# A change to a kernel

A Trainium2 kernel in Tile. Each change is traced through the code before it is run; then its result is given, and at the end why.

## The inputs

From the reference program:

~~~python
D_MODEL = 1024
BATCH = 1
SEQ = 256
DEPTH = 2
CTX_LEN = 256
GRID_W = 64
MLA_HEADS = 8
QK_NOPE_DIM = 64
QK_ROPE_DIM = 32
QK_HEAD_DIM = QK_NOPE_DIM + QK_ROPE_DIM
V_HEAD_DIM = 64
Q_LORA_RANK = 256
KV_LORA_RANK = 128
MLA_OUT = MLA_HEADS * V_HEAD_DIM
CONV_DIM = 512
CONV_K = 3
IN_SPLITS = [Q_LORA_RANK,
             Q_LORA_RANK + KV_LORA_RANK,
             Q_LORA_RANK + KV_LORA_RANK + QK_ROPE_DIM,
             Q_LORA_RANK + KV_LORA_RANK + QK_ROPE_DIM + CONV_DIM,
             Q_LORA_RANK + KV_LORA_RANK + QK_ROPE_DIM + 2 * CONV_DIM]
D_IN = Q_LORA_RANK + KV_LORA_RANK + QK_ROPE_DIM + 3 * CONV_DIM
KV_COL_START = Q_LORA_RANK
KV_COL_END = Q_LORA_RANK + KV_LORA_RANK + QK_ROPE_DIM
MIX_WIDTH = MLA_OUT + CONV_DIM
D_FF = 2816
N_MOD = 9
ROPE_BASE = 10000.0
EPS = 1e-6
Q_BLOCK = 128
ATTN_SCALE = 1.0 / math.sqrt(QK_HEAD_DIM)
DEPTH_2 = 1
D_MIX = D_MODEL
ML_HEADS = 4
ML_HEAD_DIM = 128
ML_WIDTH = ML_HEADS * ML_HEAD_DIM
HG_HEADS = 4
CONV_W = 3
def setup_inputs(seed=0):
    out = dict(first_inputs(seed))
    for name, value in second_inputs(seed + 1).items():
        if name != "x":
            out[name + "_2"] = value
    return out
def setup_inputs(seed=0):
    import zlib
    import numpy as np
    out = dict(_drawn_inputs(seed))
    spreads = {}
    factors = {'ctx': 3.245,
     'b_ada': 3.037,
     'q_norm_w': 8.0,
     'kv_norm_w': 8.0,
     'norm1_w_2': 2.976,
     'mlstm_norm_w_2': 14.704,
     'hgrn_lb_logits_2': 8.0,
     'hgrn_norm_w_2': 3.113,
     'norm2_w_2': 6.541}
    for name, (base, spread) in spreads.items():
        noise = np.random.default_rng([zlib.crc32(name.encode()), seed]).standard_normal(out[name].shape)
        drawn = base * np.exp(spread * noise) if base else spread * noise
        out[name] = __import__('jax').numpy.asarray(drawn.astype(out[name].dtype))
    for name, factor in factors.items():
        out[name] = (out[name] * factor).astype(out[name].dtype)
    return out
~~~

## The kernel

This version passes the check below. Parts that the changes do not touch are left out, as marked.

~~~python
import math
from collections import deque
from contextlib import ExitStack
import numpy as np
import concourse.bass as bass
import concourse.tile as tile
from concourse import mybir
F32 = mybir.dt.float32
F32R = mybir.dt.float32r
I32 = mybir.dt.int32
U8 = mybir.dt.uint8
AF = mybir.ActivationFunctionType
# ... lines 13 to 15 left out
P = 128
T = 256
D = 1024
KD = 8
FF = 2816
NF = 22
# ... lines 22 to 25 left out
CHUNKS = [(0, 6), (6, 12), (12, 18), (18, 22)]
CTX = slice(0, T)
LAT = slice(T, 2 * T)
ALL = slice(0, 2 * T)
BOTH = [(CTX, 0), (LAT, 1)]
# ... lines 31 to 36 stand in the diff
    def __init__(self):
        self.cols, self.at, self.n = [], {}, 0
    def add(self, name, a):
        a = np.ascontiguousarray(a, np.float32)
        assert a.shape[0] == P
        self.at[name] = (self.n, a.shape[1])
        self.cols.append(a)
        self.n += a.shape[1]
    def array(self):
        return np.concatenate(self.cols, axis=1)
def _ktiles(w):
    K, M = w.shape
# ... lines 49 to 57 stand in the diff
    ar = (t // 64).astype(np.float32)[None, :] * inv[:, None]
    ac = (t % 64).astype(np.float32)[None, :] * inv[:, None]
    cos = np.concatenate([np.cos(ar), np.cos(ar), np.cos(ac), np.cos(ac)], axis=0)
    sin = np.concatenate([-np.sin(ar), np.sin(ar), -np.sin(ac), np.sin(ac)], axis=0)
    return cos.astype(np.float32), sin.astype(np.float32)
_SWAP = np.concatenate([np.arange(8, 16), np.arange(0, 8), np.arange(24, 32), np.arange(16, 24)])
def _layout(a):
    a = {k: np.asarray(v) for k, v in a.items()}
    out = {}
    out["xT"] = np.ascontiguousarray(
        np.concatenate([a["ctx"][0], a["x"][0]], axis=0).T.reshape(KD, P, 2 * T))
    out["c2T"] = np.ascontiguousarray(a["ctx_2"][0].T.reshape(KD, P, T))
    pk = _Pack()
    out["cc"] = np.concatenate([np.stack([_fm(a["c_ctx"]), _fm(a["c"][0])], axis=2).reshape(P, 16),
                                np.stack([_fm(a["c_ctx_2"]), _fm(a["c_2"][0])], axis=2).reshape(P, 16)], axis=1)
    pk.add("ident", np.eye(P, dtype=np.float32))
    pk.add("norm_w", _fm(a["norm_w"]))
    pk.add("b_ada", _fm(a["b_ada"]))
# ... lines 76 to 81 left out
    rope = np.zeros((P, T), np.float32)
# ... lines 83 to 85 left out
    pk.add("b_mod", _fm(a["b_mod_2"]))
    pk.add("norm1_w", _fm(a["norm1_w_2"]))
    pk.add("norm2_w", _fm(a["norm2_w_2"]))
    pk.add("final2_w", _fm(a["final_norm_w_2"]))
    gb = a["mlstm_gate_b_2"][0].reshape(4, 4)
    pk.add("gate_b", np.concatenate([np.tile(gb[i], 8) for i in (0, 2, 1, 3)])[:, None])
    pk.add("mconv", _fm(a["mlstm_conv_w_2"]))
    pk.add("mnorm", _fm(a["mlstm_norm_w_2"]))
    pk.add("hnorm", _fm(a["hgrn_norm_w_2"]))
    pk.add("fconv", _fm(a["ffn_conv_w_2"]))
    s, t = np.arange(P)[:, None], np.arange(P)[None, :]
    pk.add("tri", np.concatenate([np.where(s > t, BIG, 0.0), np.where(s < t, BIG, 0.0)], axis=1))
    out["pk"] = pk.array()
# ... lines 99 to 105 stand in the diff
            out[f"wfo{n}{i}"] = _ktiles(a[f"w_ffn{n}_out"][i])
        w = a["w_in"][i]
        kpe = w[:, 384:416]
        w = np.concatenate([w[:, 256:384], kpe, kpe, kpe, kpe[:, _SWAP], w[:, :256], w[:, 416:]], axis=1)
        out[f"win{i}"] = _ktiles(w)
        u = a["w_uq"][i].reshape(256, 8, 96)
        u = np.concatenate([u, u[:, :, 64:][:, :, _SWAP]], axis=2).reshape(256, 1024)
        out[f"wuq{i}"] = np.ascontiguousarray(u.reshape(2, P, 2, 4, P).transpose(2, 1, 3, 0, 4))
        kv = a["w_ukv"][i].reshape(128, 8, 128)
        out[f"wukv{i}"] = np.ascontiguousarray(
            np.concatenate([kv[:, :, :64].reshape(128, 512), kv[:, :, 64:].reshape(128, 512)], axis=1))
# ... lines 117 to 123 stand in the diff
    h = w[:, 2064:]
    out["w2"] = _ktiles(np.concatenate(
        [g, h[:, :512], h[:, 512:1536], w[:, 512:1024], w[:, :512], w[:, 1536:2048], h[:, 2048:]], axis=1))
    out["w2v"] = np.stack([_moving(h[:, 1536:2048]), _moving(w[:, 1024:1536])])
    out["wo2"] = _ktiles(a["w_out_2"][0])
    w = a["w_up_2"][0]
    out["wup"] = np.stack([_ktiles(w[:, :FF]), _ktiles(w[:, FF:])], axis=1)
    out["wdn"] = _ktiles(a["w_down_2"][0])
    return out, pk.at
class Trunk:
    def __init__(self, ctx, tc, aps, at):
        self.tc, self.nc, self.a, self.at = tc, tc.nc, aps, at
        pool = lambda name, bufs, **k: ctx.enter_context(tc.tile_pool(name=name, bufs=bufs, **k))
        self.cp = pool("cp", 1)
        self.xp = pool("xp", 8)
        self.ap = pool("ap", 21)
        self.wr = pool("wr", 5)
        self.ws = pool("ws", 4)
        self.tmp = pool("tmp", 8)
# ... lines 143 to 149 stand in the diff
        self.ones = self.cp.tile([P, T], F32, name="ones")
# ... lines 151 to 157 stand in the diff
        nc.sync.dma_start(out=self.pk[:, :n], in_=self.a["pk"][:, :n])
        self.ident = self.col("ident", 0, P)
        return lambda: nc.sync.dma_start(out=self.pk[:, n:], in_=self.a["pk"][:, n:])
    def col(self, name, i=0, n=1):
        o, _ = self.at[name]
        return self.pk[:, o + i:o + i + n]
    def ps(self, tag="B"):
        return self.pp.tile([P, 512], F32, tag=tag, name="ps", bufs={"A": 4, "B": 2, "O": 1}[tag])
    def next_ps(self):
        self.turn += 1
        return "OAB"[self.turn % 3]
    def slot(self, shape, dt=F32, name="a", tag="a"):
        return self.ap.tile([P] + list(shape), dt, tag=tag, name=name, **({"bufs": 4} if tag == "e" else {}))
    def pair(self, tag="a"):
        return self.slot([2, 512], F32R, "pr", tag)
    def tb(self, n=512, name="tb"):
        return self.tmp.tile([P, n], F32, tag="t", name=name)
    def ub(self, name="ub"):
        return self.tmp.tile([P, 512], F32, tag="u", name=name, bufs=2)
    def sm(self, n, name="sm"):
        return self.small.tile([P, n], F32, tag="s", name=name)
    def acc(self):
        return self.accp.tile([P, 512], F32, tag="acc", name="acc")
    def raw(self, src, shape, tag="wr"):
        t = (self.wr if tag == "wr" else self.ap).tile([P] + list(shape), F32, tag=tag, name="wr")
        self.nc.sync.dma_start(out=t, in_=src)
        return t
    def weight(self, src, a, b, pool=False):
        return self.split_w(self.raw(src, [a, b]), a, b, pool)
    def split_w(self, raw, a, b, pool=False, tag="ws"):
        nc = self.nc
        w = (self.ws if tag == "ws" else self.ap).tile([P, 2, a, b], F32R, tag=tag, name="ws")
        nc.scalar.copy(w[:, 0], raw)
        (nc.gpsimd if pool else nc.vector).tensor_tensor(out=w[:, 1], in0=raw, in1=w[:, 0], op=ALU.subtract)
# ... lines 192 to 197 left out
        mm(ps, sh, mh, start=start, stop=False)
        mm(ps, sh, ml, start=False, stop=False)
        mm(ps, sl, mh, start=False, stop=stop)
    def proj(self, h, w, sl, tag="B", hsl=None):
        ps = self.ps(tag)
# ... lines 203 to 207 left out
    def proj_n(self, h, ws, sls, tags):
        pss = [self.ps(t) for t in tags]
        n = len(h)
        for sl in sls:
            for k0, k1 in ((0, n - 5), (n - 5, n)):
                order = [(k, i) for k in range(k0, k1) for i in range(len(ws))]
                for k, i in order if k0 == 0 else sorted(order, key=lambda o: o[1]):
# ... lines 215 to 217 left out
        return pss
    def silu_c(self, name):
        nc = self.nc
        c32 = self.cp.tile([P, 2 * KD + 30], F32, name="c32_" + name)
        nc.vector.memset(c32, 0.0)
# ... lines 223 to 233 stand in the diff
            ps = box["ps"]
            for k, wt in zip((k0, k0 + 1), wts):
                for j in range(4):
                    nc.tensor.matmul(ps[32 * j:32 * j + 32], c32[:, 2 * k:2 * k + 32], wt[:, j, :],
                                     start=k == 0, stop=k == KD - 1)
            if k0 < KD - 2:
                return
# ... lines 241 to 249 stand in the diff
        while self.done < n and self.queue:
            self.done += 1
            load, piece = self.queue.popleft()
            piece(self.loaded.popleft() if self.loaded else load("wr"))
# ... lines 254 to 290 stand in the diff
            nc.scalar.activation(acc[:, sl], src[:, sl], AF.Square, scale=w)
        else:
            sq = self.tb(512, "sq")
            nc.scalar.activation(sq[:, sl], src[:, sl], AF.Square, scale=w)
            (nc.gpsimd if pool else nc.vector).tensor_tensor(out=acc[:, sl], in0=acc[:, sl], in1=sq[:, sl],
                                                             op=ALU.add)
    def rsqrt_small(self, ms, n):
# ... lines 298 to 303 left out
        for _ in range(3):
# ... lines 305 to 308 left out
    def rsmall(self, acc, n, sl):
        nc = self.nc
        c0, c1 = sl.start // P, sl.stop // P
        nt = c1 - c0
        ps = self.ps("A")
        for c in range(c0, c1):
            nc.tensor.matmul(ps[:, c - c0:c - c0 + 1], acc[:, c * P:c * P + P], self.ones[:, 0:1],
# ... lines 316 to 319 left out
    def spread(self, r, nt, sl):
        nc = self.nc
        dg = self.tb(512, "dg")
        nc.vector.tensor_tensor(out=dg[:, :nt * P].rearrange("p (c t) -> p c t", t=P),
                                in0=self.ident.unsqueeze(1).to_broadcast([P, nt, P]),
                                in1=r.unsqueeze(2).to_broadcast([P, nt, P]), op=ALU.mult)
        pr = self.ps("A")
        nc.tensor.matmul(pr[:, sl], self.ones[:, 0:P], dg[:, :nt * P], start=True, stop=True)
        return pr
    def rstat(self, acc, n, sl):
        return self.spread(self.rsmall(acc, n, sl), (sl.stop - sl.start) // P, sl)
    def modulate(self, h, x, r, A, sh, k, sl, s):
# ... lines 332 to 335 left out
        nc.scalar.activation(h[k][:, 0, sl], t[:, sl], AF.Identity, bias=sh[:, k, s:s + 1])
        nc.vector.scalar_tensor_tensor(out=h[k][:, 1, sl], in0=t[:, sl], scalar=sh[:, k, s:s + 1],
                                       in1=h[k][:, 0, sl], op0=ALU.add, op1=ALU.subtract)
    def norms(self, x, A, sh, streams, each=None, bg=0, pre=None):
        acc = self.acc()
        if len(streams) > 1:
            self.ahead(bg)
        h, todo = [], []
        for i, (sl, s) in enumerate(streams):
            for m in range(KD):
                if each:
                    each(m, sl, s)
                self.sumsq(acc, x[m], sl, m == 0, pool=len(streams) > 1)
                if pre and i == len(streams) - 1 and m == 3:
                    self.pre = [self.weight(src, KD, P) for src in pre]
                    self.ahead(bg)
                if todo:
                    h.append(self.pair())
                    todo.pop(0)()
            r = self.rstat(acc, D, sl)
            todo = [lambda k=k, r=r, sl=sl, s=s: self.modulate(h, x, r, A, sh, k, sl, s) for k in range(KD)]
            if i == len(streams) - 1:
                self.bg(bg)
        for f in todo:
            if len(h) < KD:
                h.append(self.pair())
            f()
        return h
    def residual(self, ps, x, gate, m, streams):
        for sl, s in streams:
            self.nc.vector.scalar_tensor_tensor(out=x[m][:, sl], in0=ps[:, sl], scalar=gate[:, m, s:s + 1],
                                                in1=x[m][:, sl], op0=ALU.mult, op1=ALU.add)
    def down_group(self, src, k0, nk, m0, nm, pool=False):
        return self.split_w(self.raw_group(src, k0, nk, m0, nm), nm * nk, P, pool)
    def raw_group(self, src, k0, nk, m0, nm):
        raw = self.wr.tile([P, nm * nk, P], F32, tag="wr", name="wr")
        self.nc.sync.dma_start(out=raw.rearrange("p (m k) c -> p m k c", k=nk),
                               in_=src[m0:m0 + nm, :, k0:k0 + nk, :].rearrange("m p k c -> p m k c"))
        return raw
    def down(self, x, acts, w, j, m, sl, gate, streams, tag=None, hsl=None):
        ps = self.proj(acts, w[:, :, j:j + len(acts), :], sl, tag or self.next_ps(), hsl)
        self.residual(ps, x, gate, m, streams)
    def tail(self, x, acts, src, k0, gate, hsl=None, pool=False):
        nk = len(acts)
        nm = KD // nk
        ws = []
        for g in range(nk):
            if 2 * g < nk:
                w = self.down_group(src, k0, nk, nm * g, nm, pool)
                ws += [w[:, :, nk * i:nk * i + nk] for i in range(nm)]
            else:
                raw = self.raw_group(src, k0, nk, nm * g, nm)
                for i in range(0, nm, 4 // nk):
                    w = self.split_w(raw[:, nk * i:nk * i + 4], 4, P, pool, "a")
# ... lines 390 to 396 stand in the diff
                n = ups(f)
                up(f, acts[f - c0:f - c0 + n])
# ... lines 399 to 415 stand in the diff
            n = len(out)
            ws = self.pre if f == 0 else [self.weight(wi[f, u], KD, P) for u in range(2)]
            if f == 0 and self.begun:
                pss, self.begun = self.begun, None
                for ps, w in zip(pss, ws):
                    for k in range(4, KD):
                        self.mm3(ps, w[:, 0, k, :], w[:, 1, k, :], h[k][:, 0], h[k][:, 1], False, k == KD - 1)
            else:
                pss = self.proj_n(h, ws, [s[0] for s in streams] if f == 0 else [sl],
                                  ["A", "A", "B", "B"] if n == 2 else ["AAB"[f % 3]] * 2)
            for i, a in enumerate(out):
                sg = self.tb(512, "sg")
                nc.scalar.activation(sg[:, sl], pss[2 * i][:, sl], AF.Silu)
                nc.vector.tensor_tensor(out=sg[:, sl], in0=sg[:, sl], in1=pss[2 * i + 1][:, sl], op=ALU.mult)
                self.split(sg[:, sl], a, sl)
        return self.ffn(x, sl, lambda f: 2 if f == 0 else 1, up, wo, gate, streams, bg)
    def small_norm(self, src, n, nw, sl):
        nc = self.nc
        acc = self.acc()
        for i, s in enumerate(src):
            self.sumsq(acc, s, sl, i == 0)
        r = self.rstat(acc, n, sl)
        out = []
        for i, s in enumerate(src):
# ... lines 440 to 444 left out
            out.append(pr)
        return out
    def rope(self, ps, out):
        nc = self.nc
        rp = self.col("rope", 0, T)
        t = self.tb(512, "rp")
# ... lines 451 to 457 stand in the diff
        streams = BOTH if full else ONLY_LAT
        W = lambda j: self.weight(win[j], KD, P)
        conv = []
        cw = self.col("conv_w", 12 * li, 12)
        s0 = 0 if full else 1
        v3 = lambda t: t.rearrange("p (s t) -> p s t", t=T)[:, s0:]
        def conv_tile(j):
            gc = self.proj(h, W(8 + j), osl)
            u = self.ub("cu")
# ... lines 467 to 469 left out
            y = self.ub("cy")
# ... lines 471 to 473 left out
            for tap, o, i in ((0, slice(1, T), slice(0, T - 1)), (2, slice(0, T - 1), slice(1, T))):
                nc.vector.scalar_tensor_tensor(out=v3(y)[:, :, o], in0=v3(u)[:, :, i],
                                               scalar=cw[:, 4 * tap + j:4 * tap + j + 1], in1=v3(y)[:, :, o],
                                               op0=ALU.mult, op1=ALU.add)
            yield
            gb = self.proj(h, W(4 + j), osl)
            nc.vector.tensor_tensor(out=y[:, osl], in0=y[:, osl], in1=gb[:, osl], op=ALU.mult)
# ... lines 481 to 487 stand in the diff
                yield from conv_tile(j)
            for g in range(4):
                w = self.down_group(wo, 4, 4, 2 * g, 2)
# ... lines 491 to 497 stand in the diff
                next(fill, None)
        lat = self.slot([2, 512], name="lat", tag="e")
        lat2 = self.slot([2, 512], name="lat2", tag="e")
        ws = self.pre
        if full:
# ... lines 503 to 510 left out
        for i, cq in enumerate(cqs):
            nc.scalar.copy(lat2[:, i, osl], cq[:, osl])
        step()
        kvn, = self.small_norm([lat[:, 0]], 128, self.col("kv_norm_w", li, 1), ALL)
        cqn = self.small_norm([lat2[:, 0], lat2[:, 1]], 256, self.col("q_norm_w", 2 * li, 2), osl)
        step()
        wkv = self.weight(self.a[f"wukv{li}"].rearrange("p (k m) -> p k m", m=512), 2, 512)
        kt, qt, vt = [], [], []
        for j in range(4):
            ps = self.ps("A")
            jj = slice(P * j, P * j + P)
            self.mm3(ps, wkv[:, 0, 0, jj], wkv[:, 1, 0, jj], kvn[:, 0], kvn[:, 1], True, True)
            k2 = self.slot([2, 512], name="kt")
            for o in range(2):
                nc.scalar.copy(k2[0:64, o], ps[64 * o:64 * o + 64])
                nc.gpsimd.tensor_copy(k2[64:96, o], krot[64:96])
                kt.append(k2[:, o])
        step()
        for j in range(4):
            ps = self.ps("A")
            jj = slice(P * j, P * j + P)
# ... lines 532 to 535 left out
            vt.append(v2[:, j % 2])
        for hd in range(HEADS):
            if hd % 4 == 0:
                wq = self.weight(self.a[f"wuq{li}"][hd // 4].rearrange("p h k m -> p (h k) m"), KD, P)
# ... lines 540 to 546 left out
            qt.append(q)
        att, pos = [], {}
        units = [(pr, tq) for pr in range(4) for tq in range(0 if full else 2, 4)]
        def weights(pr, tq):
            n = (2 if tq < 2 else 4) * P
            pes = []
            for hd in (2 * pr, 2 * pr + 1):
                S = self.ps("A")
# ... lines 555 to 560 left out
                nc.scalar.activation(pe[:, :n], S[:, :n], AF.Exp, bias=st[:, 1:2], scale=ATTN_SCALE,
# ... lines 562 to 565 left out
                pes.append(pe)
            return pes
        def apply(pr, tq, pes):
# ... lines 569 to 574 left out
            for o, pe in enumerate(pes):
                pt = self.ps("A")
# ... lines 577 to 583 left out
                pts.append(s)
# ... lines 585 to 594 left out
            att.append(a)
        pes = weights(*units[0])
        for i, u in enumerate(units):
            step(1 if full else 2)
# ... lines 599 to 602 left out
        for g in range(2):
            w = self.down_group(wo, 0, 2, 4 * g, 4)
            for i in range(4):
                self.down(x, att[:2], w, 2 * i, 4 * g + i, osl, gate, streams)
        return self.tail(x, att[2:], wo, 2, gate)
    def start(self):
# ... lines 609 to 611 left out
        for m in range(KD):
            t = self.xp.tile([P, 512], F32, tag="x", name="x")
            nc.sync.dma_start(out=t, in_=self.a["xT"][m])
            x.append(t)
# ... lines 616 to 619 left out
    def first_vector(self, half, v, tag):
        nc = self.nc
        mod, A = self.mod[0], self.A[0]
        fs = slice(4 * half, 4 * half + 4)
        ps = self.pp.tile([P, 256], F32, tag="G", name="pg", bufs=1) if tag == "G" else self.ps(tag)
        for q in range(4):
            wt = self.raw(self.a["wstart"][half, v, q].rearrange("p k j n -> p (k j) n"), [8, P], "a")
            for k in range(2):
                for j in range(4):
                    nc.tensor.matmul(ps[32 * j:32 * j + 32, :P], self.c32[:, 4 * q + 2 * k:4 * q + 2 * k + 32],
                                     wt[:, 4 * k + j], start=q + k == 0, stop=q + k == 4)
        tr = self.tmp.tile([P, 256], F32, tag="g", name="gtr", bufs=1)
        nc.vector.transpose(out=tr[:, :P], in_=ps[:, :P])
        tr = tr[:, :P].rearrange("p (f i) -> p f i", i=32)
        nc.vector.tensor_tensor(
            out=mod[:, v, fs], in0=tr[:, :, 0:2],
            in1=self.col("b_ada", 8 * v + 4 * half, 4).unsqueeze(2).to_broadcast([P, 4, 2]), op=ALU.add)
        if v:
            self.gain(A[:, 0, fs], mod[:, 1, fs], self.col("norm_w", 4 * half, 4))
    def first_norm(self, x):
        acc = self.acc()
        self.first_vector(0, 1, "G")
        self.first_vector(0, 0, "O")
        for m in range(KD):
            self.sumsq(acc, x[m], ALL, m == 0)
        r = self.rstat(acc, D, ALL)
        wi = self.a["wfi10"]
        self.pre = [self.weight(wi[f, u], KD, P) for f in range(2) for u in range(2)]
        h = [self.pair() for _ in range(KD)]
        def half(k0):
            for k in range(k0, k0 + 4):
                for sl, s in BOTH:
                    self.modulate(h, x, r, self.A[0][:, 0], self.mod[0][:, 0], k, sl, s)
        half(0)
        self.begun = [self.ps(t) for t in "AABB"]
        for k in range(4):
            for i, (ps, w) in enumerate(zip(self.begun, self.pre)):
                if (k, i) == (2, 0):
                    self.first_vector(1, 1, "G")
# ... lines 659 to 661 left out
        half(4)
        return h
    def layers(self):
        nc = self.nc
        x, h = self.start()
# ... lines 667 to 683 stand in the diff
            self.sumsq(acc, x[k], CTX, k == 0)
        rc = self.sm(2, "rc")
        nc.vector.tensor_copy(rc, self.rsmall(acc, D, CTX))
        return x, each, rc
    def lower_bound(self):
        nc = self.nc
        l0, l1 = self.col("lb", 0, 8), self.col("lb", 8, 8)
        c1 = self.cp.tile([P, 8], F32, name="c1")
# ... lines 692 to 699 left out
        nc.vector.tensor_tensor(out=c1, in0=e1, in1=mx, op=ALU.mult)
        nc.vector.tensor_scalar(out=c1, in0=c1, scalar1=1.0 - 2.0 ** -23, scalar2=0.5, op0=ALU.min, op1=ALU.mult)
        self.c1 = c1
    def dwconv(self, y, ps, name, stride, j, lat, ctx=None):
        nc = self.nc
        w = lambda dy, dx: self.col(name, (3 * (dy + 1) + dx + 1) * stride + j)
        sl = slice(ctx.start if ctx else lat.start, lat.stop)
        nc.scalar.activation(y[:, sl], ps[:, sl], AF.Identity, scale=w(0, 0))
        v = lambda t: t[:, lat].rearrange("p (r c) -> p r c", c=64)
        cut = lambda d, n: (slice(max(0, -d), n - max(0, d)), slice(max(0, d), n - max(0, -d)))
        for dy in (0, -1, 1):
            for dx in (0, -1, 1):
                if dy == 0 and dx == 0:
                    continue
# ... lines 714 to 725 left out
    def head_out(self, ss, ht, gates, nw, out):
# ... lines 727 to 732 left out
        for hd in range(4):
            pt = self.ps("A")
# ... lines 735 to 741 left out
            nc.scalar.activation(out[hd][:, 0], g, AF.Copy, scale=nwh[:, hd:hd + 1])
            nc.vector.scalar_tensor_tensor(out=out[hd][:, 1], in0=g, scalar=nwh[:, hd:hd + 1],
                                           in1=out[hd][:, 0], op0=ALU.mult, op1=ALU.subtract)
    def block2(self, x, each, rc):
        nc = self.nc
        tt, stt, ts = nc.vector.tensor_tensor, nc.vector.scalar_tensor_tensor, nc.vector.tensor_scalar
        mm, act = nc.tensor.matmul, nc.scalar.activation
        self.lower_bound()
# ... lines 750 to 757 stand in the diff
        acc, acc2 = self.acc(), self.acc()
        fw = self.col("final_w", 0, 8)
        for m in range(KD):
            each(m, LAT, 1)
            self.sumsq(acc, x[m], LAT, m == 0)
            self.sumsq(acc2, x[m], LAT, m == 0, fw[:, m:m + 1], pool=True)
# ... lines 764 to 770 stand in the diff
        for i, a_ in enumerate((acc, acc2)):
            for c in range(2):
                mm(ps[:, 2 * i + c:2 * i + c + 1], a_[:, T + c * P:T + c * P + P], self.ones[:, 0:1],
                   start=True, stop=True)
        ms = self.sm(4, "ms")
        ts(out=ms, in0=ps[:, 0:4], scalar1=1.0 / D, scalar2=None, op0=ALU.mult)
        ts(out=ms[:, 0:2], in0=ms[:, 0:2], scalar1=EPS, scalar2=None, op0=ALU.add)
# ... lines 778 to 780 left out
        tt(out=dg.rearrange("p (c t) -> p c t", t=P), in0=self.ident.unsqueeze(1).to_broadcast([P, 4, P]),
           in1=rr.unsqueeze(2).to_broadcast([P, 4, P]), op=ALU.mult)
        pr = self.ps("A")
        mm(pr, self.ones[:, 0:P], dg, start=True, stop=True)
        for k in range(KD):
            t = self.tb(512, "nt")
            stt(out=t[:, LAT], in0=x[k][:, LAT], scalar=fA[:, k, 1:2], in1=pr[:, LAT], op0=ALU.mult, op1=ALU.mult)
            act(h[k][:, 0, LAT], t[:, LAT], AF.Identity, bias=mod[:, 0, k, 1:2])
            stt(out=h[k][:, 1, LAT], in0=t[:, LAT], scalar=mod[:, 0, k, 1:2], in1=h[k][:, 0, LAT],
                op0=ALU.add, op1=ALU.subtract)
        for k in range(KD):
            stt(out=x[k][:, LAT], in0=x[k][:, LAT], scalar=fw[:, k:k + 1], in1=pr[:, CTX], op0=ALU.mult, op1=ALU.mult)
        b2 = Block2(self, x)
        first = self.proj_n(h, ws, [CTX, LAT], "AABB")
        b2.gates(first[0])
        for i in range(8):
            b2.z(first[i + 1] if i < 3 else self.proj(h, W(5 + i), ALL), i // 4, i % 4)
# ... lines 798 to 804 left out
        W = lambda j, pool=False: self.weight(self.a["w2"][j], KD, P, pool)
        def values(which):
            pv = []
            def part(q):
# ... lines 809 to 811 left out
                for kk in range(2):
                    hk = h[2 * q + kk]
                    for j in range(4):
                        jj = slice(j * P, j * P + P)
# ... lines 816 to 820 left out
        mk = [lambda hd=hd: b2.mk_(self.proj(h, W(13 + hd, True), ALL, "A"), hd) for hd in range(4)]
        mq = [lambda hd=hd: b2.mq_(self.proj(h, W(17 + hd), LAT, "A"), hd) for hd in range(4)]
        mo = [lambda hd=hd: b2.mo_(self.proj(h, W(21 + hd), LAT, "A"), hd) for hd in range(4)]
        hg = [lambda hd=hd: b2.hg_(self.proj(h, W(25 + hd), LAT, "A"), hd) for hd in range(4)]
        lv = [lambda i=i: b2.level(i) for i in range(9)]
# ... lines 826 to 833 stand in the diff
        def out_h(g):
            w = self.down_group(wo2, 4, 4, 2 * g, 2)
            for i in range(2):
                self.down(x, b2.mix[4:], w, 4 * i, 2 * g + i, LAT, mod[:, 2], ONLY_LAT, "A", hl)
# ... lines 838 to 844 left out
        mo[1]()
        b2.finish_h()
        b2.mlstm1(2)
        mo[2]()
# ... lines 849 to 866 stand in the diff
            if n == 2:
                pss = self.proj_n(h, ws, [LAT], "AABB")
            else:
                pss = [self.proj(h, w, LAT, "AAB"[f % 3]) for w in ws]
            for i, a in enumerate(out):
                ys = []
                for gu in range(2):
                    y = self.tb(512, "y")
                    self.dwconv(y, pss[2 * i + gu], "fconv", 44, 22 * gu + f + i, LAT)
                    ys.append(y[:, LAT])
                act(ys[0], ys[0], AF.Silu)
                tt(out=ys[0], in0=ys[0], in1=ys[1], op=ALU.mult)
                self.split(ys[0], a, LAT)
        each = self.ffn(x, LAT, lambda f: 2 if f == 0 else 1, up, self.a["wdn"], mod[:, 5], ONLY_LAT, pool=8)
        acc = self.acc()
        for m in range(KD):
            each(m, LAT, 1)
            self.sumsq(acc, x[m], LAT, m == 0)
        r = self.rstat(acc, D, LAT)
        fw = self.col("final2_w", 0, 8)
        for m in range(KD):
# ... lines 888 to 892 left out
class Block2:
    def __init__(self, t, x):
        self.t, self.nc, self.c1 = t, t.nc, t.c1
        self.mh, self.hh = [u[:, CTX] for u in x[:4]], [u[:, CTX] for u in x[4:]]
        self.ssm, self.ssh = (t.cp.tile([P, 8], F32, name=n) for n in ("ssm", "ssh"))
        self.hq = t.slot([4, T], name="hq")
        self.kc, self.kl, self.bc, self.bl = ([None, None] for _ in range(4))
# ... lines 900 to 902 left out
    def gates(self, pg):
# ... lines 904 to 906 left out
        gb = t.col("gate_b")
        H, F, B = slice(0, 64), slice(0, 32), slice(32, 64)
        gi, gf = t.slot([2, 512], name="gi"), t.slot([2, 512], name="gf")
        ig, bs, lf, l2 = gi[:, 0], gi[:, 1], gf[:, 0], gf[:, 1]
        act(ig[H], pg[0:64], AF.Identity, bias=gb[0:64])
        act(lf[H], pg[64:128], AF.Identity, bias=gb[64:128])
        act(l2[H], lf[H], AF.Abs)
        act(l2[H], l2[H], AF.Tanh, scale=0.5)
        act(l2[H], l2[H], AF.Ln, scale=0.5, bias=0.5)
# ... lines 916 to 918 left out
        for src, dst, op in ((lf, bs, ALU.add), (a, mx, ALU.max)):
            if op == ALU.max:
                tt(out=a[H], in0=ig[H], in1=bs[H], op=ALU.subtract)
            for r, parts in ((F, [(src[F, CTX], dst[F, CTX], dst[F, T - 1:T]), (src[F, LAT], dst[F, LAT], None)]),
                             (B, [(rv(src, CTX), rv(dst, CTX), dst[B, 0:1]), (rv(src, LAT), rv(dst, LAT), None)])):
                init = 0.0
                for s, o, nxt in parts:
                    if op == ALU.max:
                        scan(out=o, data0=s, data1=s, initial=init, op0=op, op1=op)
                    else:
                        scan(out=o, data0=t.ones[r, :T], data1=s, initial=init, op0=ALU.mult, op1=op)
# ... lines 930 to 934 left out
        pc = t.ps("A")
# ... lines 936 to 942 left out
        act(self.cols[:, 256:], pc[:, 256:384], AF.Exp, scale=-1.0)
    def twice_silu(self, out, src):
        th = self.t.tb(512, "th")[:, :src.shape[-1]]
        self.nc.scalar.activation(th, src, AF.Tanh, scale=0.5)
# ... lines 947 to 949 left out
    def z(self, ps, d, hd):
        t, nc = self.t, self.nc
        if hd == 0:
            self.kc[d], self.kl[d] = t.slot([4, T], name="kc"), t.slot([4, T], name="kl")
            self.nc1 = t.sm(4, "nc1")
            nc.vector.tensor_scalar(out=self.nc1, in0=self.c1[:, 4 * d:4 * d + 4], scalar1=-1.0, scalar2=None,
                                    op0=ALU.mult)
        th = t.tb(512, "th")
        nc.scalar.activation(th, ps, AF.Tanh, scale=0.5)
# ... lines 959 to 970 left out
    def ctx(self, d):
        t, nc = self.t, self.nc
        ek, eq = t.slot([4, T], name="ek", tag="e"), t.slot([4, T], name="eq", tag="e")
        last = T - 1 if d == 0 else 0
        for hd in range(4):
            nc.scalar.activation(ek[:, hd], self.bc[d][:, hd], AF.Exp, scale=-1.0,
                                 bias=self.bc[d][:, hd, last:last + 1])
# ... lines 978 to 986 left out
            ps = t.ps("A")
# ... lines 988 to 1024 left out
        for half in range(2):
            ps = t.ps("A")
# ... lines 1027 to 1055 left out
        po = t.ps("A")
# ... lines 1057 to 1091 left out
    def mlstm1(self, hd):
# ... lines 1093 to 1096 left out
        S = [t.ps("A"), t.ps("A")]
# ... lines 1098 to 1102 left out
        for d in range(2):
            row = 32 * d + hd
# ... lines 1105 to 1121 left out
            for s in range(2):
                cs = slice(0, T) if s == fs else slice(s * P, s * P + P)
# ... lines 1124 to 1126 left out
    def mlstm2(self, hd):
        t, nc = self.t, self.nc
        tt, stt, ts = nc.vector.tensor_tensor, nc.vector.scalar_tensor_tensor, nc.vector.tensor_scalar
# ... lines 1130 to 1140 left out
        for q in range(2):
            for d in range(2):
                row = 32 * d + hd
# ... lines 1144 to 1159 left out
        for _ in range(4):
# ... lines 1161 to 1177 left out
    arrays, at = _layout(inputs)
# ... lines 1179 to 1189 left out
~~~

## The check

Each version is built for the chip and then run in the instruction-level simulator with its race detector on. The run must end, and the outputs must be finite and agree with the reference within bounds. A version can fail by a data race, a semaphore race, a deadlock, NaN or inf, wrong values, a read of memory that it has not written, or a refusal by the build. The simulator fills memory that was never written with NaN and refuses most reads of bytes that still belong to an earlier tile. Tile gives a tile its slot at its first write; tiles of one tag take their slots in the order in which the code first writes them, while other ready work may be reordered; a deadlock over slots is found when the kernel is built.

## Change 1, to the kernel above

~~~diff
--- before.py
+++ after.py
@@ -31,6 +31,9 @@
 ONLY_LAT = [(LAT, 1)]
 ONLY_CTX = [(CTX, 0)]
 BIG = 1e30
+PE_VECS = [(0, 2), (0, 7), (0, 8), (1, 4), (2, 1), (2, 2), (2, 3), (2, 4), (2, 5)]
+DVE_VECS = [(0, 3, 2), (0, 4, 2), (0, 5, 2), (0, 6, 2), (1, 0, 2), (1, 1, 2), (1, 2, 2), (1, 3, 2),
+            (1, 5, 1), (1, 6, 1), (1, 7, 1), (1, 8, 1), (2, 0, 2)]
 def _fm(v):
     return np.moveaxis(np.asarray(v).reshape(-1, P), 1, 0)
 class _Pack:
@@ -49,9 +52,11 @@
     return np.ascontiguousarray(w.reshape(K // P, P, M // P, P).transpose(2, 1, 0, 3))
 def _moving(w):
     return np.ascontiguousarray(w.reshape(4, 2, P, 512).transpose(0, 2, 1, 3))
-def _gemv(w, nv):
-    w = w.reshape(8, P, nv, 8, 4, 32)
-    return np.ascontiguousarray(w.transpose(2, 0, 1, 4, 3, 5))
+def _gemv(w):
+    return w.reshape(8, P, 8, 4, 32).transpose(0, 1, 3, 2, 4)
+def _gemv_rows(w, rows):
+    w = w.reshape(8, P, 2, 4, 4, 32)
+    return w.transpose(*((2, 0) if rows == 2 else (0, 2)), 1, 4, 3, 5).reshape(8, 2, P, 512)
 def _rope_tables():
     t = np.arange(T)
     inv = (10000.0 ** (-np.arange(0, 16, 2, dtype=np.float64) / 16)).astype(np.float32)
@@ -99,7 +104,6 @@
     lev = [((s ^ t) >= h) & ((s ^ t) < 2 * h) for h in (32, 16, 8, 4, 2, 1)] + [s == t]
     out["msk"] = np.ascontiguousarray(np.stack(lev, axis=1).astype(np.float32))
     for i in range(2):
-        out[f"wada{i}"] = _gemv(a["w_ada"][i], 9)
         for n in (1, 2):
             w = a[f"w_ffn{n}_in"][i]
             out[f"wfi{n}{i}"] = np.stack([_ktiles(w[:, :FF]), _ktiles(w[:, FF:])], axis=1)
@@ -117,7 +121,9 @@
         out[f"wo{i}"] = _ktiles(a["w_out"][i])
     w = a["w_ada"][0][:, :2 * D].reshape(4, 2, P, 2, 2, 4, 4, 32)
     out["wstart"] = np.ascontiguousarray(w.transpose(4, 3, 0, 2, 1, 6, 5, 7)).reshape(2, 2, 4, P, 2, 4, P)
-    out["wmod"] = _gemv(a["w_mod_2"][0], 6)
+    vec = lambda li, v: (a["w_ada"][li] if li < 2 else a["w_mod_2"][0])[:, v * D:v * D + D]
+    out["wvp"] = np.stack([_gemv(vec(li, v)) for li, v in PE_VECS])
+    out["wvd"] = np.stack([_gemv_rows(vec(li, v), rows) for li, v, rows in DVE_VECS])
     w = a["w_in_2"][0]
     g = w[:, 2048:2064].reshape(D, 4, 4)
     g = np.concatenate([np.tile(g[:, i], (1, 8)) for i in (0, 2, 1, 3)], axis=1)
@@ -143,7 +149,7 @@
         self.accp = pool("accp", 2)
         self.small = pool("small", 24)
         self.pp = pool("pp", 4, space=PSUM)
-        self.turn, self.done = 0, 8
+        self.turn, self.done, self.done2 = 0, 0, 0
         nc = self.nc
         self.cc = self.cp.tile([P, 32], F32, name="cc")
         nc.sync.dma_start(out=self.cc, in_=aps["cc"])
@@ -151,7 +157,7 @@
         nc.vector.memset(self.ones, 1.0)
         self.pk = self.cp.tile([P, aps["pk"].shape[1]], F32, name="pk")
         self.msk = self.cp.tile([P, 7, P], U8, name="msk")
-        self.queue, self.loaded = deque(), deque()
+        self.queue, self.loaded, self.queue2, self.loaded2 = deque(), deque(), deque(), deque()
     def constants(self):
         nc = self.nc
         n = self.at["lb"][0]
@@ -223,11 +229,11 @@
         o = 16 * (name == "c2")
         nc.scalar.activation(c32[:, :2 * KD], self.cc[:, o:o + 16], AF.Silu)
         return c32
-    def modvec(self, c32, w, v, bias, out, then=None):
+    def modvec(self, c32, w, bias, out, then):
         nc = self.nc
         box = {}
         def load(k0, tag):
-            return [self.raw(w[v, k].rearrange("p j f i -> p j (f i)"), [4, 256], tag) for k in (k0, k0 + 1)]
+            return [self.raw(w[k].rearrange("p j f i -> p j (f i)"), [4, 256], tag) for k in (k0, k0 + 1)]
         def piece(k0, wts):
             if k0 == 0:
                 box["ps"] = self.pp.tile([P, 256], F32, tag="G", name="pg", bufs=1)
@@ -241,9 +247,9 @@
             tr = self.tmp.tile([P, 256], F32, tag="g", name="gtr", bufs=1)
             nc.vector.transpose(out=tr, in_=ps)
             nc.vector.tensor_tensor(
-                out=out, in0=tr.rearrange("p (f i) -> p f i", i=32)[:, :, 0:2], in1=bias().unsqueeze(2).to_broadcast([P, 8, 2]), op=ALU.add)
-            if then:
-                then()
+                out=out, in0=tr.rearrange("p (f i) -> p f i", i=32)[:, :, 0:2],
+                in1=bias().unsqueeze(2).to_broadcast([P, 8, 2]), op=ALU.add)
+            then()
         for k in range(0, KD, 2):
             self.queue.append((lambda tag, k=k: load(k, tag), lambda wts, k=k: piece(k, wts)))
     def bg(self, n):
@@ -254,37 +260,88 @@
     def ahead(self, n):
         for load, _ in list(self.queue)[len(self.loaded):max(n - self.done, 0)]:
             self.loaded.append(load("a"))
+    def modvec2(self, c32, w, rows, bias, out, then):
+        nc = self.nc
+        box = {}
+        def load(i):
+            ts = [self.ub("gw") for _ in range(2)]
+            for j, t in enumerate(ts):
+                nc.sync.dma_start(out=t, in_=w[i, j])
+            return ts
+        def piece(i, wts):
+            i0 = i % 4 if rows == 2 else i
+            if i0 == 0:
+                box["acc"] = [self.acc() for _ in range(2)]
+            for j, wt in enumerate(wts):
+                for a, k, row in ([(0, 2 * i0 + j, 0), (1, 2 * i0 + j, 1)] if rows == 2 else [(j, i, 1)]):
+                    acc, c = box["acc"][a], c32[:, 2 * k + row:2 * k + row + 1]
+                    if k == 0:
+                        nc.vector.tensor_scalar(out=acc, in0=wt, scalar1=c, scalar2=None, op0=ALU.mult)
+                    else:
+                        nc.vector.scalar_tensor_tensor(out=acc, in0=wt, scalar=c, in1=acc, op0=ALU.mult, op1=ALU.add)
+        def total(half):
+            ps = self.pp.tile([P, 256], F32, tag="G", name="pg", bufs=1)
+            for a, acc in enumerate(box["acc"]):
+                for j in range(4):
+                    nc.tensor.matmul(ps[32 * j:32 * j + 32, a * P:a * P + P], self.ones[:, 0:32],
+                                     acc[:, j * P:j * P + P], start=True, stop=True)
+            tr = self.tmp.tile([P, 256], F32, tag="g", name="gtr", bufs=1)
+            nc.vector.transpose(out=tr, in_=ps)
+            tr = tr.rearrange("p (a f i) -> p f a i", a=2, i=32)
+            b = bias()
+            if rows == 2:
+                o = slice(4 * half, 4 * half + 4)
+                nc.vector.tensor_tensor(out=out[:, o], in0=tr[:, :, :, 0],
+                                        in1=b[:, o].unsqueeze(2).to_broadcast([P, 4, 2]), op=ALU.add)
+            else:
+                for a in range(2):
+                    o = slice(4 * a, 4 * a + 4)
+                    nc.vector.tensor_tensor(out=out[:, o], in0=tr[:, :, a:a + 1, 0], in1=b[:, o].unsqueeze(2), op=ALU.add)
+            if half or rows == 1:
+                then()
+        for i in range(8):
+            self.queue2.append((lambda i=i: load(i), lambda wts, i=i: piece(i, wts)))
+            if i == 7 or (i == 3 and rows == 2):
+                self.queue2.append((None, lambda wts, i=i: total(i // 4 if rows == 2 else 0)))
+    def bg2(self, n, last):
+        first = True
+        while self.done2 < n and self.queue2 and (first or self.queue2[0][0]):
+            self.done2 += 1
+            load, piece = self.queue2.popleft()
+            first = False
+            if load is None:
+                piece(None)
+                continue
+            wts = self.loaded2.popleft() if self.loaded2 else load()
+            piece(wts)
+            for load, _ in list(self.queue2)[:min(2, last - self.done2)]:
+                if load is not None:
+                    self.loaded2.append(load())
+                    break
     def modulations(self):
         nc = self.nc
         self.c32 = c32 = self.silu_c("c")
-        c32b = self.silu_c("c2")
-        self.mod, self.A = [], []
-        for li in range(2):
-            mod = self.cp.tile([P, 9, KD, 2], F32, name=f"mod{li}")
-            A = self.cp.tile([P, 3, KD, 2], F32, name=f"A{li}")
-            self.mod.append(mod)
-            self.A.append(A)
-            for v in range(0 if li else 2, 9):
-                def then(v=v, li=li, mod=mod, A=A):
-                    if v % 3 == 1:
-                        self.gain(A[:, v // 3], mod[:, v], self.col("norm_w", 24 * li + 8 * (v // 3), 8))
-                    if v in (2, 8):
-                        nc.vector.tensor_scalar(out=mod[:, v], in0=mod[:, v], scalar1=0.5, scalar2=None, op0=ALU.mult)
-                self.modvec(c32, self.a[f"wada{li}"], v, lambda v=v, li=li: self.col("b_ada", 72 * li + 8 * v, 8),
-                            mod[:, v], then)
-        mod = self.cp.tile([P, 6, KD, 2], F32, name="mod2")
-        A = self.cp.tile([P, 2, KD, 2], F32, name="A2")
-        self.mod.append(mod)
-        self.A.append(A)
-        for v in range(6):
-            def then(v=v, mod=mod, A=A):
+        cs = [c32, c32, self.silu_c("c2")]
+        self.mod = [self.cp.tile([P, n, KD, 2], F32, name=f"mod{i}") for i, n in enumerate((9, 9, 6))]
+        self.A = [self.cp.tile([P, n, KD, 2], F32, name=f"A{i}") for i, n in enumerate((3, 3, 2))]
+        def vec(li, v, rs, add):
+            out = self.mod[li][:, v, :, rs]
+            def then():
                 if v % 3 == 1:
-                    self.gain(A[:, v // 3], mod[:, v], self.col("norm1_w" if v == 1 else "norm2_w", 0, 8))
-            self.modvec(c32b, self.a["wmod"], v, lambda v=v: self.col("b_mod", 8 * v, 8), mod[:, v], then)
+                    w = (self.col("norm_w", 24 * li + 8 * (v // 3), 8) if li < 2 else
+                         self.col("norm1_w" if v == 1 else "norm2_w", 0, 8))
+                    self.gain(self.A[li][:, v // 3, :, rs], out, w)
+                if li < 2 and v in (2, 8):
+                    nc.vector.tensor_scalar(out=out, in0=out, scalar1=0.5, scalar2=None, op0=ALU.mult)
+            add(lambda: self.col("b_ada", 72 * li + 8 * v, 8) if li < 2 else self.col("b_mod", 8 * v, 8), out, then)
+        for i, (li, v) in enumerate(PE_VECS):
+            vec(li, v, slice(0, 2), lambda *a, i=i, li=li: self.modvec(cs[li], self.a["wvp"][i], *a))
+        for i, (li, v, rows) in enumerate(DVE_VECS):
+            vec(li, v, slice(2 - rows, 2),
+                lambda *a, i=i, li=li, rows=rows: self.modvec2(cs[li], self.a["wvd"][i], rows, *a))
     def gain(self, out, scale, w):
-        self.nc.vector.scalar_tensor_tensor(out=out, in0=scale, scalar=1.0,
-                                            in1=w.unsqueeze(2).to_broadcast([P, w.shape[1], 2]), op0=ALU.add,
-                                            op1=ALU.mult)
+        self.nc.vector.scalar_tensor_tensor(out=out, in0=scale, scalar=1.0, in1=w.unsqueeze(2).to_broadcast(out.shape),
+                                            op0=ALU.add, op1=ALU.mult)
     def sumsq(self, acc, src, sl, first, w=1.0, pool=False):
         nc = self.nc
         if first:
@@ -390,7 +447,7 @@
                     ws += [w[:, :, nk * j:nk * j + nk] for j in range(4 // nk)]
         return lambda m, sl, s: self.down(x, acts, ws[m], 0, m, sl, gate, [(sl, s)], hsl=hsl)
     def ffn(self, x, sl, ups, up, wo, gate, streams, bg=(0, 0), pool=0):
-        pend, f, n0 = [], 0, self.done
+        pend, f, n0, d0 = [], 0, self.done, self.done2
         for c0, c1 in CHUNKS:
             acts = [self.pair("e" if i < 2 else "a") for i in range(c1 - c0)]
             while f < c1:
@@ -399,17 +456,16 @@
                 f += n
                 while len(pend) >= max(c1 - f + 1, 1):
                     pend.pop(0)()
-                if c0 == 0:
-                    self.bg(n0 + (bg[0] - n0) * f / c1)
-                else:
-                    self.bg(bg[0] + (bg[1] - bg[0]) * (f - CHUNKS[1][0]) / (NF - CHUNKS[1][0]))
+                self.bg(min(n0 + (bg[0] - n0) * f / CHUNKS[0][1], bg[0]))
+                f0 = CHUNKS[0][1] if n0 < bg[0] else 0
+                self.bg2(min(d0 + (bg[1] - d0) * max(f - f0, 0) / (NF - 2 - f0), bg[1]), bg[1])
             if c1 == NF:
                 return self.tail(x, acts, wo, c0, gate, pool=pool)
             def one(m, c0=c0, c1=c1, acts=acts):
                 w = self.weight(wo[m, :, c0:c1, :], c1 - c0, P, m < pool)
                 self.down(x, acts, w, 0, m, sl, gate, streams)
             pend = [lambda m=m, one=one: one(m) for m in range(KD)]
-    def swiglu(self, x, h, wi, wo, gate, streams, bg):
+    def swiglu(self, x, h, wi, wo, gate, streams, bg=(0, 0)):
         nc = self.nc
         sl = slice(streams[0][0].start, streams[-1][0].stop)
         def up(f, out):
@@ -451,7 +507,7 @@
         nc.vector.tensor_tensor(out=t[64:96, :T], in0=ps[64:96, LAT], in1=rp[64:96], op=ALU.mult)
         nc.vector.tensor_tensor(out=t[64:96, T:], in0=ps[96:128, LAT], in1=rp[96:128], op=ALU.mult)
         nc.vector.tensor_tensor(out=out[64:96, LAT], in0=t[64:96, :T], in1=t[64:96, T:], op=ALU.add)
-    def mixer(self, li, x, h, gate, full, bg):
+    def mixer(self, li, x, h, gate, full):
         nc = self.nc
         win, wo = self.a[f"win{li}"], self.a[f"wo{li}"]
         osl = ALL if full else LAT
@@ -481,7 +537,6 @@
             c = self.pair("e" if j < 2 else "a")
             self.split(y[:, osl], c, osl)
             conv.append(c)
-            self.bg(bg[0])
             yield
         def beneath():
             for j in range(4):
@@ -491,7 +546,6 @@
                 for i in range(2):
                     self.down(x, conv, w, 4 * i, 2 * g + i, osl, gate, streams, "B")
                     yield
-                self.bg(bg[0] + (bg[1] - bg[0]) * (g + 1) / 4)
         fill = beneath()
         def step(n=1):
             for _ in range(n):
@@ -667,17 +721,17 @@
         (m0, m1, m2), (A0, A1, A2) = self.mod, self.A
         w = lambda n: (self.a[f"wfi{n}"], self.a[f"wfo{n}"])
         up = lambda n: [self.a[f"wfi{n}"][f, u] for f in range(2) for u in range(2)]
-        each = self.swiglu(x, h, *w("10"), m0[:, 2], BOTH, (12, 20))
-        h = self.norms(x, A0[:, 1], m0[:, 3], BOTH, each, 25, [self.a["win0"][j] for j in range(4)])
-        each = self.mixer(0, x, h, m0[:, 5], True, (26, 32))
-        h = self.norms(x, A0[:, 2], m0[:, 6], BOTH, each, 37, up("20"))
-        each = self.swiglu(x, h, *w("20"), m0[:, 8], BOTH, (38, 44))
-        h = self.norms(x, A1[:, 0], m1[:, 0], BOTH, each, 49, up("11"))
-        each = self.swiglu(x, h, *w("11"), m1[:, 2], BOTH, (50, 56))
-        h = self.norms(x, A1[:, 1], m1[:, 3], BOTH, each, 61, [self.a["win1"][j] for j in range(4)])
-        each = self.mixer(1, x, h, m1[:, 5], False, (62, 68))
-        h = self.norms(x, A1[:, 2], m1[:, 6], ONLY_LAT, each, 72, up("21"))
-        each = self.swiglu(x, h, *w("21"), m1[:, 8], ONLY_LAT, (74, 80))
+        each = self.swiglu(x, h, *w("10"), m0[:, 2], BOTH, (4, 40))
+        h = self.norms(x, A0[:, 1], m0[:, 3], BOTH, each, 8, [self.a["win0"][j] for j in range(4)])
+        each = self.mixer(0, x, h, m0[:, 5], True)
+        h = self.norms(x, A0[:, 2], m0[:, 6], BOTH, each, 12, up("20"))
+        each = self.swiglu(x, h, *w("20"), m0[:, 8], BOTH, (12, 80))
+        h = self.norms(x, A1[:, 0], m1[:, 0], BOTH, each, 16, up("11"))
+        each = self.swiglu(x, h, *w("11"), m1[:, 2], BOTH, (16, 126))
+        h = self.norms(x, A1[:, 1], m1[:, 3], BOTH, each, 20, [self.a["win1"][j] for j in range(4)])
+        each = self.mixer(1, x, h, m1[:, 5], False)
+        h = self.norms(x, A1[:, 2], m1[:, 6], ONLY_LAT, each, 24, up("21"))
+        each = self.swiglu(x, h, *w("21"), m1[:, 8], ONLY_LAT)
         acc = self.acc()
         for k in range(KD):
             nc.sync.dma_start(out=x[k][:, CTX], in_=self.a["c2T"][k])
@@ -750,8 +804,7 @@
         mod, A = self.mod[2], self.A[2]
         raw = self.raw(self.a["msk"], [7, P])
         nc.vector.tensor_copy(self.msk, raw)
-        self.bg(80)
-        self.ahead(84)
+        self.ahead(28)
         h = [self.pair() for _ in range(KD)]
         pc = self.spread(rc, 2, CTX)
         W = lambda j: self.weight(self.a["w2"][j], KD, P)
@@ -764,7 +817,7 @@
             self.modulate(h, x, pc, A[:, 0], mod[:, 0], m, CTX, 0)
             if m == 3:
                 ws = [W(j) for j in (0, 5, 6, 7)]
-        self.bg(84)
+        self.bg(28)
         fA = self.cp.tile([P, KD, 2], F32, name="fA")
         tt(out=fA, in0=A[:, 0], in1=fw.unsqueeze(2).to_broadcast([P, KD, 2]), op=ALU.mult)
         ps = self.ps("A")
@@ -826,8 +879,7 @@
         v0, v1 = values(0), values(1)
         order = [v0[0], lv[0], mk[0], v0[1], lv[1], mk[1], v0[2], lv[2], mk[2], v0[3], lv[3], mk[3],
                  v1[0], lv[4], mq[0], lv[5], v1[1], lv[6], mq[1], v1[2], lv[7], mq[2], lv[8], v1[3], mq[3]]
-        for i, f in enumerate(order):
-            self.bg(84 + i // 3)
+        for f in order:
             f()
         hl = slice(0, T)
         wo2 = self.a["wo2"]
@@ -849,18 +901,17 @@
         b2.mlstm2(1)
         mo[3]()
         b2.mlstm1(3)
-        self.ahead(92)
         out_h(0)
         b2.mlstm2(2)
         out_h(1)
         b2.mlstm2(3)
         out_h(2)
         out_h(3)
-        self.bg(92)
+        self.bg(32)
         b2.finish_m()
         wup = self.a["wup"]
         h = self.norms(x, A[:, 1], mod[:, 3], ONLY_LAT, self.tail(x, b2.mix[:4], wo2, 0, mod[:, 2], hl),
-                       96, pre=[wup[f, u] for f in range(2) for u in range(2)])
+                       36, pre=[wup[f, u] for f in range(2) for u in range(2)])
         def up(f, out):
             n = len(out)
             ws = self.pre if f == 0 else [self.weight(wup[f, u], KD, P, True) for u in range(2)]
~~~

### Trace

1. Hunks, in order.
 - `PE_VECS`/`DVE_VECS`: 9 and 13 modulation vectors; 22 + the start ones (0,0),(0,1) make 24 = 9+9+6.
 - `_gemv`, `_gemv_rows`: new host layouts; `wvp` is [9,8,P,4,8,32], `wvd` is [13,8,2,P,512]; `wada*`, `wmod` go.
 - `__init__`: `done` starts at 0; `done2`, `queue2`, `loaded2` are new.
 - `modvec`: one vector per array, `then` is required.
 - `modvec2`/`bg2`: DVE weighted sums; tags "u" (2 slots), "acc" (2), PSUM "G" (1), "g" (1).
 - `modulations`, `gain`: queues refilled; `gain` broadcasts to `out.shape`.
 - `ffn`, `swiglu`, `mixer`, `layers`, `block2`: new schedule of background work.

2. Layouts. For two rows, column = half·512+f·128+j·32+i; `transpose(2,0,1,4,3,5)` gives [half,k,p,j,f,i], and the reshape to (8,2,...) makes i = 4·half+k//2 and j = k%2. `piece` uses `2 * i0 + j` with `i0 = i % 4`: trip i=0 has k=0,1; i=3 has 6,7; i=4 restarts at k=0. For one row, [k,half,...] gives i=k and j=half, matching `[(j, i, 1)]`. `c32[:, 2 * k + row]` matches `np.stack(..., axis=2)`, with row 1 the latent one. The layouts agree.

3. `total`. `ones[:, 0:32]` as stationary and acc columns of j (128 wide) put 32 equal rows at `ps[32j:32j+32, a*P:...]`. The 32×32 block transpose gives tr[32j+i, a·128+f·32+r], so index 0 of the last axis holds feature f·128+32j+i. `"p (a f i) -> p f a i"` gives [P,4,2,32], and `[:, :, :, 0]` is [P,4,2], equal to `out[:, o]`. With one row, `a:a+1` gives [P,4,1] for half a, and `out` is `mod[:, v, :, 1:2]`. Every matmul has `start=True, stop=True`. Clearing the bank's written bits when the a=1 columns start leaves the finished a=0 data unharmed, since the Trainium skill's PSUM page says bits are cleared, not data. All 256 columns on all 128 partitions are written before the transpose.

4. Operands. `tensor_scalar` and `scalar_tensor_tensor` read SBUF fp32 with a [P,1] fp32 pointer scalar and write SBUF. The transpose and matmul have the forms `modvec` already uses. In `piece` the first write of acc is at k == 0 (i0=0, j=0), for both a in either branch: with rows=1, i=0 gives (0,0,1) and (1,0,1). Nothing is read unwritten.

5. Can "G", one slot, be demanded by `total` while `modvec` holds it over four pieces? In `ffn` 1, n0=0 and bg[0]=4: at f=6, `min(4·6/6, 4)` is 4, so the vector closes. `f0` is 6, hence `bg2` has target 0 until f=7. In `ffn` 2, n0=12=bg[0]; in `ffn` 3, n0=16=bg[0]; so no piece is open. All norms targets (8,12,16,20,24,28,32,36) are multiples of 4. The two users never overlap.

6. Does `bg2` finish by the last call? A call stops before a total unless it comes first: `(first or self.queue2[0][0])`. Entries: 4·10=40, then 80, +4·9=116, +10=126.
 - `ffn` 1, n=40(f−6)/14: f=7 → 3 done; f=8 → 4, stop at the total; f=9 → total, then to 9; f=14 → 23; f=18 → 34; f=20 → 39, stop; f=21 → 40.
 - `ffn` 2, n=40+2f: f=2 → 44, f=5 → 49, f=11 → 62, f=20 → 79, f=21 → 80.
 - `ffn` 3, n=80+2.3f: f=2 → 85, f=4 → 88, f=12 → 108, f=20 → 125, f=21 → 126.
 f runs to 22, so each finishes with a call to spare.

7. Slots of "u". A load takes both slots. After `piece(wts)` one later load is issued, looking past a total by the slice of 2; a total consumes no `loaded2` entry, so at most one load waits. At 39 of 40, `min(2, 40-39)` is 1 and shows only the total, so no prefetch survives into the mixer, whose `self.ub("cu")` needs the tag. The prefetch follows, in code, the reads of the pair it replaces.

8. Slots of "acc". Two are taken at i0 == 0 and last read in `total`, which precedes the next i0 == 0. `norms` and `small_norm` take theirs before or after the whole `ffn` loop; the norm that consumes `tail` starts after f=22. No circular wait is formed.

9. Producers before readers. Gate `m0[:, 2]`: done at f=6, first used in chunk 1's `pend`. m0 3–6 by 40, before `norms` with A0[1] and m0[3]. (0,7) at 8, (0,8) at 12. m1 0–3 by 80, (1,4) at 16. m1 5–8 only for row 1: readers are `mixer` with `full` False, `norms` ONLY_LAT, `swiglu` ONLY_LAT and `each(m, LAT, 1)`, all s=1, so column 0 stays unread. (2,0) by 126, (2,1) at 20; (2,2) at 24 before `out_h`; (2,3) at 28, (2,4) at 32 before the norm, (2,5) at 36 before the last `ffn`. The half scaling stays on `li < 2 and v in (2, 8)`.

10. Does the default `bg=(0, 0)` misbehave with done=24, done2=126? `min(..., bg[0])` gives at most 0, so both loops are idle; the divisor is 20. In `mixer` both visible uses of `bg` leave with the parameter; that function's left-out lines cannot be judged.

11. Prefetch in tag "a": `ahead` now covers four pieces, 8 tiles, where the early norms had five (20 to 25). `bg(32)` has no `ahead`, so it loads to "wr", two of five slots, each consumed at once. Demand does not grow.

12. Closures: `then` and `out` belong to each `vec` call; i, li and rows are bound as defaults. `gain` with [P,8,1] broadcasts [P,8,1] to itself, and `first_vector` gets [P,4,2] as before. SBUF and PSUM tags keep their sizes.

13. No fault was found. The riskiest new access is `total`'s "G" tile beside `modvec`'s open accumulation, closed by `f0 = CHUNKS[0][1] if n0 < bg[0] else 0` and targets in multiples of 4. Next is "u" shared with the mixer, closed by `min(2, last - self.done2)`. The version is expected to pass; the residual risk lies in left-out lines.

Verdict before the run: it passes the check (chance of passing: 88 in 100).

### Result

The version passed the check.

## Why change 1 passed

A near version deadlocked:

~~~text
DeadlockException: Deadlock detected!
Tile pg_2836 (needed by I-2837, InstMatmult from kernel.py::287) is waiting for a slot of tag 'G' of pool 'pp' (bufs=1); all of that tag's slots are held by pg_2704.
Tile acc_3066 (needed by I-3081, InstActivation from kernel.py::339) is waiting for a slot of tag 'acc' (without tag= or offset=, a tile's tag is its name) of pool 'accp' (bufs=2); all of that tag's slots are held by acc_2491, acc_2492.
Tile ws_3321 (needed by I-3322, InstTensorCopy from kernel.py::196) is waiting for a slot of tag 'ws' (without tag= or offset=, a tile's tag is its name) of pool 'ws' (bufs=4); all of that tag's slots are held by ws_3042, ws_3306, ws_3311, ws_3316.
[cut]
~~~

From that version to this one (the hunks that bear on the fault; 4 others are left out):

~~~diff
--- before.py
+++ after.py
@@ -448,6 +457,7 @@
                 while len(pend) >= max(c1 - f + 1, 1):
                     pend.pop(0)()
-                self.bg(n0 + (bg[0] - n0) * f / CHUNKS[0][1])
-                self.bg2(min(d0 + (bg[1] - d0) * f / (NF - 2), bg[1]), bg[1])
+                self.bg(min(n0 + (bg[0] - n0) * f / CHUNKS[0][1], bg[0]))
+                f0 = CHUNKS[0][1] if n0 < bg[0] else 0
+                self.bg2(min(d0 + (bg[1] - d0) * max(f - f0, 0) / (NF - 2 - f0), bg[1]), bg[1])
             if c1 == NF:
                 return self.tail(x, acts, wo, c0, gate, pool=pool)
~~~

The fragile place is tag `G`, one slot shared by two queues. A `modvec` vector holds it over four pieces; `total` needs it while holding both `acc` slots.

In the passing version `min(..., bg[0])` stops `bg` at 4 in the first `ffn`. The four pieces are done by f=5, and `f0` keeps `bg2` idle until f=7. All later `bg` targets are multiples of 4, so no vector is open when a `total` runs.

The near version had no clamp; with this version's `(4, 40)`, `n0 + (bg[0] - n0) * f / CHUNKS[0][1]` gives 4·19/6 = 12.7 at f=19, so piece 13 opens a fourth vector. At f=20 it has 14 pieces done, while the target of `bg2` reaches 40, whose last entry is a `total`. At f=22 the target 14.7 leaves 15 done. Piece 16 is issued only by the `norms` with target 16, behind earlier `norms` whose `sumsq` needs an `acc` slot.

That fits the message: a matmul's `pg_2836` waits on `pg_2704`, and an activation's `acc_3066` waits on `acc_2491` and `acc_2492`. Which vector owns `pg_2704` is likely, not printed. The deciding rule, that a tile waits while its tag's one slot is held, comes from the message and the stated slot rule.

On a chip. No chip run of this version is shown, and a pass in the simulator leaves that open.

The trace in hindsight. The forecast was right. Step 5 decided it: it asked whether `modvec` can hold `G` while `total` wants it, and closed it with `f0` and targets in multiples of 4; step 13 named the same access. Step 8 covered the `acc` side.

Step 5 is false in "at f=6, `min(4·6/6, 4)` is 4, so the vector closes": at f=5 the target is 3.33, `while self.done < n` runs the fourth piece, and it closes there. Step 9's "done at f=6" is false for the same reason: f=5. Step 5 also lists 28 and 32 as norms targets; they are the calls `self.bg(28)` and `self.bg(32)` in `block2`. Step 4's "(i0=0, j=0), for both a in either branch" is false for one row: `[(j, i, 1)]` first writes a=1 at j=1, still at k == 0.

The counts of step 6 recompute as written. The pass settles the slot doubts for the build, and the ordering doubts for the simulator only. Step 10 left unseen `mixer` lines open.

To carry over. When two background queues share a single-slot tile tag, run each queue's target formula to the last loop trip, and check that a multi-piece holder is never left open, least of all past the loop, when the other queue asks for the slot.
